# A change to a kernel

A Trainium2 kernel in Tile. Each change is traced through the code before it is run; then its result is given, and at the end why.

## The inputs

From the reference program:

~~~python
D_MODEL = 1024
BATCH = 1
SEQ = 1024
DEPTH = 1
PLE_DIM = 256
D_MIX = D_MODEL
RET_HEADS = 4
RET_HEAD_DIM = 128
RET_WIDTH = RET_HEADS * RET_HEAD_DIM
RET_CHUNK = 128
MLA_HEADS = 8
MLA_NOPE_DIM = 64
MLA_ROPE_DIM = 32
MLA_QK_DIM = MLA_NOPE_DIM + MLA_ROPE_DIM
MLA_V_DIM = 64
MLA_WIDTH = MLA_HEADS * MLA_V_DIM
MLA_Q_LORA = 384
MLA_KV_LORA = 256
Q_BLOCK = 128
IN_COLS = 4 * RET_WIDTH + MLA_Q_LORA + MLA_KV_LORA + MLA_ROPE_DIM
D_FF = ((8 * D_MODEL // 3 + 255) // 256) * 256
ROPE_BASE = 10000.0
EPS = 1e-6
kernel_name = "hybrid_retention_mla_parallel_heads"
_drawn_inputs = setup_inputs
def setup_inputs(seed: int = 0) -> dict:
    key = jax.random.key(seed)
    ks = jax.random.split(key, 24)
    L = DEPTH
    def nrm(k, shape, fan_in):
        return jax.random.normal(k, shape, jnp.float32) * (fan_in ** -0.5)
    def gain(k, shape):
        return 1.0 + 0.05 * jax.random.normal(k, shape, jnp.float32)
    return {
        "x": jax.random.normal(ks[0], (BATCH, SEQ, D_MODEL), jnp.float32),
        "p": jax.random.normal(ks[1], (DEPTH, BATCH, SEQ, PLE_DIM), jnp.float32),
        "positions": jnp.broadcast_to(jnp.arange(SEQ, dtype=jnp.int32)[None], (BATCH, SEQ)),
        "pre_mix_norm": gain(ks[2], (L, D_MODEL)),
        "w_in": nrm(ks[3], (L, D_MODEL, IN_COLS), D_MODEL),
        "ret_gn_w": gain(ks[4], (L, RET_WIDTH)),
        "mla_q_norm": gain(ks[5], (L, MLA_Q_LORA)),
        "w_uq": nrm(ks[6], (L, MLA_Q_LORA, MLA_HEADS * MLA_QK_DIM), MLA_Q_LORA),
        "mla_kv_norm": gain(ks[7], (L, MLA_KV_LORA)),
        "w_ukv": nrm(ks[8], (L, MLA_KV_LORA, MLA_HEADS * (MLA_NOPE_DIM + MLA_V_DIM)), MLA_KV_LORA),
        "w_o": nrm(ks[9], (L, D_MIX, D_MODEL), D_MIX),
        "post_mix_norm": gain(ks[10], (L, D_MODEL)),
        "pre_ffn_norm": gain(ks[11], (L, D_MODEL)),
        "w_gate": nrm(ks[12], (L, D_MODEL, D_FF), D_MODEL),
        "w_up": nrm(ks[13], (L, D_MODEL, D_FF), D_MODEL),
        "w_down": nrm(ks[14], (L, D_FF, D_MODEL), D_FF),
        "post_ffn_norm": gain(ks[15], (L, D_MODEL)),
        "w_ple_proj": nrm(ks[16], (L, PLE_DIM, D_MODEL), PLE_DIM),
        "ple_norm": gain(ks[17], (L, D_MODEL)),
        "w_ple_gate": nrm(ks[18], (L, D_MODEL, D_MODEL), D_MODEL),
        "b_ple_gate": 0.02 * jax.random.normal(ks[19], (L, D_MODEL), jnp.float32),
    }
def setup_inputs(seed=0):
    import zlib
    import numpy as np
    out = dict(_drawn_inputs(seed))
    spreads = {}
    factors = {'mla_q_norm': 6.877,
     'mla_kv_norm': 4.89,
     'ple_norm': 3.624,
     'b_ple_gate': 8.0,
     'ret_gn_w': 8.0}
    for name, (base, spread) in spreads.items():
        noise = np.random.default_rng([zlib.crc32(name.encode()), seed]).standard_normal(out[name].shape)
        drawn = base * np.exp(spread * noise) if base else spread * noise
        out[name] = __import__('jax').numpy.asarray(drawn.astype(out[name].dtype))
    for name, factor in factors.items():
        out[name] = (out[name] * factor).astype(out[name].dtype)
    return out
~~~

## The kernel

This version passes the check below. Parts that the changes do not touch are left out, as marked.

~~~python
import math
from contextlib import ExitStack
import numpy as np
import concourse.bass as bass
import concourse.tile as tile
from concourse import mybir
from concourse._compat import with_exitstack
F32 = mybir.dt.float32
F32R = mybir.dt.float32r
I32 = mybir.dt.int32
BF16 = mybir.dt.bfloat16
AF = mybir.ActivationFunctionType
ALU = mybir.AluOpType
PSUM = bass.MemoryType.PSUM
DRAM = bass.MemoryType.DRAM
P = 128
S = 1024
D = 1024
NT = S // P
EPS = 1e-6
RH, RD = 4, 128
NH, NOPE, ROPE, VD = 8, 64, 32, 64
QK = NOPE + ROPE
QL, KVL = 384, 256
AW = QL + KVL + ROPE
AC = AW // 2
DFF = 2816
NF = DFF // P
NQ = NF // 2
NSLOT = 8
AB = 3
PLE = 256
SC = 1.0 / math.sqrt(QK)
PACK = {"ident": P, "inv_m": ROPE // 2, "w_qn": 3, "w_kvn": 2, "inv_r": 1, "w_gn": RH, "xi": RH, "zeta": RH, "decay": RH}
def _f32(v):
    return float(np.float32(v))
def _pieces(v, bits, n):
    out = []
    for _ in range(n - 1):
        e = math.floor(math.log2(abs(v)))
        q = 2.0 ** (e - bits + 1)
        out.append(math.floor(v / q) * q)
        v -= out[-1]
    return out + [_f32(v)]
TWO_PI = _pieces(2.0 * math.pi, 11, 3)
MAGIC = 1.5 * 2.0**23
MAGIC_HI = MAGIC * 4096.0
PI_LO = float(np.nextafter(np.float32(math.pi), np.float32(0)))
@with_exitstack
def hybrid_layer(ctx: ExitStack, tc: tile.TileContext, a: dict, out: bass.AP):
    nc = tc.nc
    act, dve, pool, pe, sp = nc.scalar, nc.vector, nc.gpsimd, nc.tensor, nc.sync
    const = ctx.enter_context(tc.tile_pool(name="const", bufs=1))
    small = ctx.enter_context(tc.tile_pool(name="small", bufs=4))
    dram = ctx.enter_context(tc.tile_pool(name="dram", bufs=1, space=DRAM))
    ps = ctx.enter_context(tc.tile_pool(name="ps", bufs=2, space=PSUM))
    psf = ctx.enter_context(tc.tile_pool(name="psf", bufs=1, space=PSUM))
    def ps2(name):
        return ps.tile([P, 2 * 512], F32, tag="s", name=name)
    def ps1(name, tag="t"):
        return (ps if tag == "t" else psf).tile([P, 512], F32, tag=tag, name=name)
    def split(hi, lo, src, scale=None, sub=dve):
        if scale is None:
            act.copy(out=hi, in_=src)
            sub.tensor_tensor(out=lo, in0=src, in1=hi.bitcast(F32), op=ALU.subtract)
        else:
            act.activation(hi, src, AF.Copy, scale=scale)
            dve.scalar_tensor_tensor(
                out=lo, in0=src, scalar=scale, in1=hi.bitcast(F32), op0=ALU.mult, op1=ALU.subtract
            )
    def products(dst, terms):
        n = 3 * len(terms)
        m = 0
        for wh, wl, xh, xl in terms:
            for l, r in ((wh, xh), (wh, xl), (wl, xh)):
                pe.matmul(dst, l, r, start=(m == 0), stop=(m == n - 1))
                m += 1
    def pair(name):
        return (ring.tile([P, S], F32R, tag="hi", name=f"hi_{name}"), ring.tile([P, S], F32R, tag="lo", name=f"lo_{name}"))
    def slot(src, n=S, name="w", sub=dve, stage=None, hl=None):
        raw = (raws.tile([P, S], F32, tag="raw", name=f"raw_{name}") if stage is None else stage)[:, :n]
        sp.dma_start(out=raw if len(src.shape) == 2 else raw.rearrange("p (b n) -> p b n", b=src.shape[1]), in_=src)
        hi, lo = pair(name) if hl is None else hl
        split(hi[:, :n], lo[:, :n], raw, sub=sub)
        return hi[:, :n], lo[:, :n]
    def scoped(stack, name, bufs=1, **kw):
        return stack.enter_context(tc.tile_pool(name=name, bufs=bufs, reuse_waits="tile", **kw))
    def rsqrt(dst, src, scale):
        dve.tensor_scalar(out=dst, in0=src, scalar1=scale, scalar2=EPS, op0=ALU.mult, op1=ALU.add)
        n = dst.shape[-1]
        pool.tensor_tensor(out=dst, in0=dst, in1=mhalf[:, :n], op=ALU.pow)
    def bcast(stack_pool, src, name):
        t = stack_pool.tile([P, D], F32, name=name, bufs=1)
        sp.dma_start(out=t, in_=src.broadcast_to([P, D]))
        return t
    pack = const.tile([P, sum(PACK.values())], F32, name="pack")
    mhalf = const.tile([P, 32], F32, name="mhalf")
    pool.memset(mhalf, -0.5)
    views, off = {}, 0
    for name, n in PACK.items():
        views[name] = pack[:, off : off + n]
        off += n
    ident, inv, wq, wkv, invr, gnw, xi, zeta, decay = views.values()
    kd = [dram.tile([NH * NOPE, S], F32, name=f"kd{i}") for i in range(2)]
    qd = [dram.tile([NH * NOPE, S], F32, name=f"qd{i}") for i in range(2)]
    qrd = [dram.tile([NH * ROPE, S], F32, name=f"qrd{i}") for i in range(2)]
    krd = [dram.tile([ROPE, S], F32, name=f"krd{i}") for i in range(2)]
    vd = dram.tile([NH, P, NT, 2 * VD], F32, name="vd")
    md = dram.tile([RH, P, S], F32, name="md")
    hd = [dram.tile([P, D], F32, name=f"hd{t}") for t in range(NT)]
    ed = [dram.tile([P, D], F32, name=f"ed{t}") for t in range(NT)]
    od = [dram.tile([P, D], F32, name=f"od{t}") for t in range(NT)]
    mo = [dram.tile([P, S], F32, name=f"mo{k}") for k in range(4)]
    ld = [dram.tile([7, P, 512], F32, name=f"ld{q}") for q in range(NQ)]
    td = [dram.tile([4, P, 512], F32, name=f"td{q}") for q in range(NQ)]
    st1 = ExitStack()
    st_b = ExitStack()
    big0 = scoped(st1, "big0")
    big1 = scoped(st_b, "big1", side="right")
    bh, bl = [[(big0, big1)[c].tile([P, 4, S], F32R, name=f"{n}{c}") for c in range(2)] for n in ("bh", "bl")]
    def bx(k, cs):
        return bh[k // 4][:, k % 4, cs], bl[k // 4][:, k % 4, cs]
    raws = scoped(st1, "raws", 4)
    ring = scoped(st1, "ring", NSLOT)
    st2 = ExitStack()
    pv = scoped(st2, "pv")
    wpre = pv.tile([P, S], F32, tag="cmask", name="wpre")
    stk = ExitStack()
# ... lines 129 to 134 left out
    cq = pa.tile([P, NT, AW], F32, name="cq")
    def to_features(src, t, tags, bh, bl):
        ts = slice(t * P, (t + 1) * P)
        for c in range(2):
            pt = ps1("ptf", tags[c])
            for i in range(4):
                k = 4 * c + i
                pe.transpose(pt[:, i * P : (i + 1) * P], src[:, k * P : (k + 1) * P], ident)
            v = pt.rearrange("p (k n) -> p k n", k=4)
            split(bh[c][:, :, ts], bl[c][:, :, ts], v)
    def load_in(t):
        xt = pa.tile([P, D], F32, name="xt", bufs=2)
        sp.dma_start(out=xt, in_=a["x"][t * P : (t + 1) * P])
        return xt
    def norm_in(t, xt):
        ss = small.tile([P, 1], F32, name="ss")
        act.activation(cq[:, t, :512].bitcast(BF16), xt, AF.Square, accum_out=ss)
        rsqrt(ss, ss, 1.0 / D)
        dve.scalar_tensor_tensor(out=xt, in0=xt, scalar=ss, in1=wpre, op0=ALU.mult, op1=ALU.mult)
        to_features(xt, t, "tt", bh, bl)
    krt = tb.tile([P, NT, ROPE], F32, name="krt")
    xt = load_in(0)
    sp.dma_start(out=wpre, in_=a["w_pre"].broadcast_to([P, D]))
    sp.dma_start(out=pack, in_=a["pack"])
    norm_in(0, xt)
    wa = []
    for i in range(0, 16, AB):
        m = min(AB, 16 - i)
        stage = tabs.tile([P, S], F32, tag=["tcos", "tsin"][i // AB - 4], name=f"raw_a{i}") if i // AB >= 4 else None
# ... lines 164 to 166 left out
    def wa_of(n, k, c):
        i = 2 * k + c
        return wa[i // AB][n][:, (i % AB) * AC : (i % AB + 1) * AC]
# ... lines 170 to 183 left out
    for t in range(NT):
# ... lines 185 to 188 left out
        pt = ps2(f"pa{t}")
        ca, cb = pt[:, 0:AC], pt[:, 512 : 512 + AC]
        for c, dst in ((0, ca), (1, cb)):
# ... lines 192 to 198 left out
        sst = small.tile([P, 3], F32, name="sst")
        dst = cq[:, t, :]
# ... lines 201 to 205 left out
        fac = small.tile([P, 2], F32, name="fac")
# ... lines 207 to 211 left out
        act.copy(out=krt[:, t, :], in_=cb[:, QL - AC + KVL : AC])
    RA, HR = RD // 2, ROPE // 2
    posi = tb.tile([P, NT], I32, name="posi")
    sp.dma_start(out=posi, in_=a["pos"])
    posf = tb.tile([P, NT], F32, name="posf")
    dve.tensor_copy(out=posf, in_=posi)
    angm, sin, cos = [tb.tile([P, NT, HR], F32, name=n) for n in ("angm", "msin", "mcos")]
# ... lines 219 to 225 left out
    mc = tb.tile([P, NT, ROPE], F32, name="mc")
    ms = tb.tile([P, NT, ROPE], F32, name="ms")
# ... lines 228 to 231 left out
    kr = tb.tile([P, NT, ROPE], F32, name="kr")
    kr2 = tb.tile([P, NT, ROPE], F32, name="kr2")
# ... lines 234 to 239 left out
    for hf in range(2):
# ... lines 241 to 250 left out
    def stage():
        stages.append([pq0, pq][len(stages) % 2])
        return [stages[-1].tile([P, S], F32R, name=n) for n in ("sth", "stl")]
    def store(dst, hl, rows):
        for d, s in zip(dst, hl):
            sp.dma_start(out=d, in_=s[:rows].bitcast(F32))
    hl = stage()
    pt = ps2("pkr")
# ... lines 259 to 263 left out
        pt = ps2(f"pk{j}")
        for hf in range(2):
# ... lines 266 to 272 left out
    def gate_early(h, tag):
        w = slot(a["w_rqkg"][h, 2], name=f"r{h}2")
        early[h] = pv.tile([P, S], F32, tag=tag, name=f"g{h}")
        for hf in range(2):
            cs = slice(hf * 512, (hf + 1) * 512)
            pt = ps1("pge")
            products(pt, [(w[0][:, k * P : (k + 1) * P], w[1][:, k * P : (k + 1) * P], *bx(k, cs)) for k in range(8)])
            act.copy(out=early[h][:, cs], in_=pt)
    gate_early(0, "va")
    for t in range(NT):
        pt = ps1("pv", "of"[t % 2])
        ts = slice(t * P, (t + 1) * P)
        products(pt, [(ct[3 + k][0][:, ts], ct[3 + k][1][:, ts], wkvs[k][0][:, 512:], wkvs[k][1][:, 512:]) for k in range(2)])
        vs = pq.tile([P, NH, 2 * VD], F32R, name="vs", bufs=2)
        split(vs[:, :, :VD], vs[:, :, VD:], pt.rearrange("p (h d) -> p h d", h=NH))
        sp.dma_start(out=vd[:, :, t, :].rearrange("h p d -> p h d"), in_=vs.bitcast(F32))
    wqs = [slot(a["w_uq"][k], 768, name=f"q{k}") for k in range(3)]
    for j in range(NH // 2):
        pt = ps2(f"pq{j}")
        for hf in range(2):
# ... lines 293 to 299 left out
    qr = pq.tile([P, NT, NH * ROPE], F32, name="qr")
    for u in range(NT // 2):
        pt = ps1("pqr", "of"[u % 2])
# ... lines 303 to 307 left out
        q2 = pq.tile([P, 2, NH * ROPE], F32, name="q2", bufs=2)
# ... lines 309 to 321 left out
        pt = ps2("pqt")
# ... lines 323 to 327 left out
    posb = raws.tile([P, S], I32, tag="raw", name="posb")[:, :H2]
    for i in range(2):
        sp.dma_start(out=posb[i * RA : (i + 1) * RA], in_=a["pos_row"][:, i * H2 : (i + 1) * H2].broadcast_to([RA, H2]))
    scr = [raws.tile([P, S], F32, tag="raw", name=f"scr{i}") for i in range(2)]
# ... lines 332 to 336 left out
    tcos, tsin = [tabs.tile([P, S], F32, tag=n, name=n) for n in ("tcos", "tsin")]
    for i in range(2):
        hs, cs = slice(i * RA, (i + 1) * RA), slice(i * H2, (i + 1) * H2)
        for dst, top, bot in ((tcos, rcos, rcos), (tsin, rsin, nsin)):
            sp.dma_start(out=dst[:RA, cs], in_=top[hs])
            sp.dma_start(out=dst[RA:, cs], in_=bot[hs])
    st_a.close()
    pr = scoped(stk, "pr", 2)
    tri = pr.tile([P, P], F32, name="tri", bufs=1)
    sp.dma_start(out=tri, in_=a["tri"])
    g_ret = [1.0 - 2.0 ** (-5.0 - h) for h in range(RH)]
    pending = None
    for j in range(RH // 2):
        wv = [slot(a["w_rv"][j, c], name=f"v{j}{c}") for c in range(2)]
        vt = pr.tile([P, NT, 2 * RD], F32, name="vt", bufs=1)
        for u in range(NT // 2):
            pt = ps1("prv", "of"[u % 2])
            for i in range(2):
                t = 2 * u + i
                ts = slice(t * P, (t + 1) * P)
                products(pt[:, i * 256 : (i + 1) * 256],
                         [(*bx(k, ts),
                           wv[k // 4][0][:, (k % 4) * 256 : (k % 4 + 1) * 256],
                           wv[k // 4][1][:, (k % 4) * 256 : (k % 4 + 1) * 256]) for k in range(8)])
# ... lines 361 to 363 left out
        for hh in range(2):
            h = 2 * j + hh
            wk = [slot(a["w_rqkg"][h, n], name=f"r{h}{n}") for n in range(2 if h in early else 3)]
            def proj(n, hf, dst):
                cs = slice(hf * 512, (hf + 1) * 512)
                products(dst, [(wk[n][0][:, k * P : (k + 1) * P], wk[n][1][:, k * P : (k + 1) * P],
                                *bx(k, cs)) for k in range(8)])
            rprev = None
            for hf in range(2):
# ... lines 373 to 376 left out
                qk = pr.tile([P, S], F32, name="qk")
                t2 = pr.tile([P, S], F32, name="rt", bufs=1)
                def v(ap, rows=slice(0, P)):
                    return ap[rows].rearrange("p (a n) -> p a n", a=2)
                def tab(ap, rows=slice(0, P)):
                    return ap[rows, cs].unsqueeze(1).broadcast_to([rows.stop - rows.start, 2, 512])
                top, bot = slice(0, 64), slice(64, P)
# ... lines 384 to 393 left out
                sg = pr.tile([P, 512], F32, name="sg")
# ... lines 395 to 399 left out
                sT = pr.tile([P, 4, P], F32, name="sT")
# ... lines 401 to 406 left out
                kz = pr.tile([P, 512], F32, name="kz")
# ... lines 408 to 413 left out
                for c in range(4):
# ... lines 415 to 417 left out
                    rn = pr.tile([P, P], F32, name="rn", bufs=7)
# ... lines 419 to 425 left out
                def finish(h=h, hh=hh, hf=hf, vt=vt, qT=qT, sT=sT, rs=rs, sg=sg):
# ... lines 427 to 433 left out
                    st = small.tile([P, 4, 6], F32, name="gst")
                    mv = small.tile([P, 4, 2], F32, name="gmv")
# ... lines 436 to 440 left out
                    f = small.tile([P, 4], F32, name="gf")
# ... lines 442 to 445 left out
                    gn = pr.tile([P, 512], F32, name="gn")
                    for c in range(4):
                        c1 = slice(c * P, (c + 1) * P)
                        dve.tensor_scalar(out=gn[:, c1], in0=py[:, c1], scalar1=mv[:, c, 0:1], scalar2=f[:, c : c + 1],
                                          op0=ALU.subtract, op1=ALU.mult)
                    pgt = ps1("pgt")
                    for c in range(4):
                        c1 = slice(c * P, (c + 1) * P)
                        pe.transpose(pgt[:, c1], gn[:, c1], ident)
                    dve.scalar_tensor_tensor(out=gn, in0=pgt, scalar=gnw[:, h : h + 1], in1=sg, op0=ALU.mult, op1=ALU.mult)
                    sp.dma_start(out=md[h][:, cs], in_=gn)
# ... lines 457 to 459 left out
        pending()
        pending = None
    va = pv.tile([P, NT, 2 * VD], F32R, tag="va", name="va")
    cmask = pv.tile([P, S], F32, tag="cmask", name="cmask")
    sp.dma_start(out=cmask, in_=a["cmask"])
    stk.close()
    def operand(nope, rope, h, nm):
        hl = pair(nm)
        for i in range(2):
            sp.dma_start(out=hl[i][:NOPE].bitcast(F32), in_=nope[i][h * NOPE : (h + 1) * NOPE])
            sp.dma_start(out=hl[i][NOPE:QK].bitcast(F32), in_=rope[i])
        return [t[:QK] for t in hl]
    def heads(h):
        return operand(kd, krd, h, f"k{h}") + operand(qd, [r[h * ROPE : (h + 1) * ROPE] for r in qrd], h, f"q{h}")
    first = heads(0)
    def product_to(dst, lhs, rhs, copy):
        for t in range(NT):
            ts = slice(t * P, (t + 1) * P)
            e = raws.tile([P, S], F32, tag="raw", name="fill")
            for c in range(2):
                cs = slice(c * 512, (c + 1) * 512)
                pt = ps1("fill", (yield))
                products(pt, [(l[0][:, ts], l[1][:, ts], r[0][:, cs], r[1][:, cs]) for l, r in zip(lhs, rhs)])
                copy(out=e[:, cs], in_=pt)
            sp.dma_start(out=dst[t], in_=e)
    def advance(gen, tag, n):
        for _ in range(n):
            try:
                gen.send(tag)
            except StopIteration:
                return
    wp = [slot(a["w_pp"][k], name=f"pp{k}") for k in range(2)]
    pt_ = [slot(a["pT"][k], name=f"pt{k}") for k in range(2)]
    gen = product_to(ed, pt_, wp, act.copy)
# ... lines 494 to 499 left out
    for h in range(NH):
        kh_, kl_, qh, ql = heads(h) if h else first
        if h == 2:
            for k in range(RH):
                raw = raws.tile([P, S], F32, tag="raw", name=f"mr{k}")
# ... lines 505 to 511 left out
        if h == 1:
            vb = pm.tile([P, NT, 2 * VD], F32R, name="vb", bufs=1)
        vt = va if h % 2 == 0 else vb
        sp.dma_start(out=vt.bitcast(F32), in_=vd[h])
        for gg in range(2):
            cs = slice(gg * 512, (gg + 1) * 512)
            po = ps1("po", "of"[gg] if h >= 3 else "o")
            for g in (2 * gg, 2 * gg + 1):
                pb = []
                sc = ps2("sc") if g < 2 else None
                for i in (2 * g, 2 * g + 1):
# ... lines 523 to 534 left out
                    nm = small.tile([P, 1], F32, name="nm")
# ... lines 536 to 538 left out
                    pr_ = pm.tile([P, S], F32, name="pr", bufs=5)
                    rs = small.tile([P, 1], F32, name="rs")
                    act.activation(pr_[:, :n].rearrange("p (c n) -> p c n", c=nc_), sv, AF.Exp, bias=nm, scale=-1.0,
                                   accum_out=rs)
                    ri = small.tile([P, 1], F32, name="ri")
# ... lines 544 to 547 left out
                for jj in range(g + 1):
# ... lines 549 to 552 left out
                    for m, (kk, qq) in enumerate(blk):
                        pe.transpose(pt[:, m * P : (m + 1) * P], pb[qq][:, kk * P : (kk + 1) * P], ident)
                    nn = len(blk) * P
                    th = pm.tile([P, 512], F32R, name="th", bufs=4)[:, :nn]
                    tl = pm.tile([P, 512], F32R, name="tl", bufs=4)[:, :nn]
                    split(th, tl, pt[:, :nn])
                    off = (g % 2) * 256
                    for kk in (2 * jj, 2 * jj + 1):
                        if kk < last:
                            src, dst = slice((kk % 2) * 256, (kk % 2) * 256 + 256), slice(off, off + 256)
                        else:
                            src, dst = slice(256, 384), slice(off + 128, off + 256)
                        pe.matmul(po[:, dst], vt[:, kk, :], th[:, src], start=(kk == 0), stop=False)
                        pe.matmul(po[:, dst], vt[:, kk, :], tl[:, src], start=False, stop=(kk == last))
            if h >= 2:
                advance(gen, "fo"[gg], (2, 1)[gg])
            os_ = pm.tile([P, 512], F32, name="os")
            rows = slice((h % 2) * 64, (h % 2) * 64 + 64)
            act.copy(out=os_[rows], in_=po[64:])
            dve.tensor_tensor(out=os_[rows], in0=po[:64], in1=os_[rows], op=ALU.add)
            sp.dma_start(out=mo[h // 2][rows, cs], in_=os_[rows])
        if h == 4:
            wo2 = [slot(a["w_o"][4 + k], name=f"o{4 + k}", hl=(bh[1][:, k, :], bl[1][:, k, :])) for k in range(4)]
    act.activation(small.tile([P, 1], F32, name="warm", bufs=1), rs, AF.Silu)
    advance(gen, "f", 2 * NT)
    st2.close()
    st3.close()
    st1.close()
    HALF = 512
    B11, B21, B22, T1, T2, T3, T4 = range(7)
    st_x = ExitStack()
    px = scoped(st_x, "px")
    xh, xl = [px.tile([P, 7, 4, HALF], F32R, name=n) for n in ("xh", "xl")]
    graw = scoped(st_x, "graw", 2)
    st3 = ExitStack()
    p3 = scoped(st3, "p3", 2)
    wpm = bcast(p3, a["w_post"], "wpm")
    wpf = bcast(p3, a["w_pref"], "wpf")
    def combos(t1, t2, t3, t4, b11, b12, b21, b22, eng):
        eng.tensor_tensor(out=t1, in0=b12, in1=b11, op=ALU.subtract)
        eng.tensor_tensor(out=t2, in0=b22, in1=t1, op=ALU.subtract)
        eng.tensor_tensor(out=t3, in0=b22, in1=b12, op=ALU.subtract)
        eng.tensor_tensor(out=t4, in0=b21, in1=t2, op=ALU.subtract)
    nblk = 0
    def to_operand(i, j, src):
        nonlocal nblk
        pt = ps1("ptx", "tfto"[nblk % 4])
        nblk += 1
        for k in range(4):
            pe.transpose(pt[:, k * P : (k + 1) * P], src[:, k * P : (k + 1) * P], ident)
        js = slice(j * P, (j + 1) * P)
        split(xh[:, i, :, js], xl[:, i, :, js], pt.rearrange("p (k n) -> p k n", k=4))
    even = None
    for t in range(NT):
        ts = slice(t * P, (t + 1) * P)
        mix, ht = [p3.tile([P, D], F32, name=n, bufs=3) for n in ("mix", "ht")]
        mt = p3.tile([P, 4, P], F32, name="mt", bufs=1)
        mh, ml = [p3.tile([P, 4, P], F32R, name=n) for n in ("mh", "ml")]
        for k in range(4):
            sp.dma_start(out=mt[:, k, :], in_=mo[k][:, ts])
        sp.dma_start(out=mix, in_=od[t])
        sp.dma_start(out=ht, in_=a["x"][ts])
        split(mh, ml, mt)
        pt = ps2("po3")
        for c in range(2):
            cs = slice(c * 512, (c + 1) * 512)
            products(pt[:, cs], [(mh[:, k, :], ml[:, k, :], wo2[k][0][:, cs], wo2[k][1][:, cs]) for k in range(4)])
        dve.tensor_tensor(out=mix, in0=pt, in1=mix, op=ALU.add)
        ss = small.tile([P, 1], F32, name="s3")
        act.activation(p3.tile([P, D], BF16, name="junk", bufs=1), mix, AF.Square, accum_out=ss)
        rsqrt(ss, ss, 1.0 / D)
        dve.scalar_tensor_tensor(out=mix, in0=mix, scalar=ss, in1=wpm, op0=ALU.mult, op1=ALU.mult)
        dve.tensor_tensor(out=ht, in0=ht, in1=mix, op=ALU.add)
        sp.dma_start(out=hd[t], in_=ht)
        ss = small.tile([P, 1], F32, name="s3")
        act.activation(p3.tile([P, D], BF16, name="junk", bufs=1), ht, AF.Square, accum_out=ss)
        rsqrt(ss, ss, 1.0 / D)
        dve.scalar_tensor_tensor(out=mix, in0=ht, scalar=ss, in1=wpf, op0=ALU.mult, op1=ALU.mult)
        j = t // 2
        lo_, hi_ = slice(0, HALF), slice(HALF, D)
        if t % 2 == 0:
            even = (mix, ht)
            to_operand(B11, j, mix[:, lo_])
            to_operand(B21, j, mix[:, hi_])
        else:
            e, he = even
            combos(he[:, lo_], he[:, hi_], ht[:, lo_], ht[:, hi_], e[:, lo_], mix[:, lo_], e[:, hi_], mix[:, hi_], pool)
            to_operand(B22, j, mix[:, hi_])
            for i, src in ((T2, he[:, hi_]), (T1, he[:, lo_]), (T3, ht[:, lo_]), (T4, ht[:, hi_])):
                to_operand(i, j, src)
    st_b.close()
    st3.close()
    st_g = ExitStack()
    gs = scoped(st_g, "gs", 3)
    gsl = scoped(st_g, "gsl", 4)
    gev = scoped(st_g, "gev", 1)
    gga = scoped(st_g, "gga", 2)
    def raw_quads(src, name):
        r = graw.tile([P, 4, HALF], F32, tag="w", name=f"raw_{name}")
        sp.dma_start(out=r, in_=src)
        return r
    def sums():
        return gs.tile([P, 3, HALF], F32, tag="s", name="sums")
    def halves(src, n, name):
        hi, lo = [gsl.tile([P, 2, HALF], F32R, tag=h, name=f"{h}_{name}")[:, :n] for h in ("gh", "gl")]
        split(hi, lo, src)
        return [(hi[:, i], lo[:, i]) for i in range(n)]
    def gate_up_weights(name, q):
        r = raw_quads(a[name][q], name)
        s = sums()
        pool.tensor_tensor(out=s[:, 1], in0=r[:, 2], in1=r[:, 3], op=ALU.add)
        pool.tensor_tensor(out=s[:, 0], in0=s[:, 1], in1=r[:, 0], op=ALU.subtract)
        pool.tensor_tensor(out=s[:, 2], in0=r[:, 1], in1=s[:, 0], op=ALU.subtract)
        pool.tensor_tensor(out=r[:, 2], in0=r[:, 0], in1=r[:, 2], op=ALU.subtract)
        yield from halves(r[:, 0:2], 2, name)
        s2, s1 = halves(s[:, 0:2], 2, name)
        yield s2
        yield s1
        s3, a22 = halves(r[:, 2:4], 2, name)
        yield s3
        yield from halves(s[:, 2:3], 1, name)
        yield a22
    ORDER = ((B11, 0), (B21, 1), (T2, 0), (T1, 1), (T3, 0), (B22, 1), (T4, 0))
    def block_products(name, q):
        pt = ps2("gu")
        banks = pt[:, :HALF], pt[:, HALF:]
        fresh = [True, True, False, True, False, False, False]
        for n, (wh, wl) in enumerate(gate_up_weights(name, q)):
            i, b = ORDER[n]
            m = 0
            for k in range(4):
                ks = slice(k * P, (k + 1) * P)
                for l, r in ((wh, xh), (wh, xl), (wl, xh)):
                    pe.matmul(banks[b], l[:, ks], r[:, i, k, :], start=(fresh[n] and m == 0), stop=(m == 11),
                              skip_group_check=True)
                    m += 1
            yield banks[b]
    def blocks(name, q, use):
        s1, u2, s5 = [gev.tile([P, HALF], F32, name=n, bufs=(2 if n == "s1" else 1)) for n in ("s1", "u2", "s5")]
        g = block_products(name, q)
        act.copy(out=s1, in_=next(g))
        dve.tensor_tensor(out=s1, in0=next(g), in1=s1, op=ALU.add)
        use(0, s1)
        act.copy(out=u2, in_=next(g))
        act.copy(out=s5, in_=next(g))
        dve.tensor_tensor(out=s5, in0=next(g), in1=s5, op=ALU.add)
        use(3, s5)
        dve.tensor_tensor(out=u2, in0=next(g), in1=u2, op=ALU.add)
        use(1, u2)
        use(2, next(g))
    KEPT = (0, 2, 1, 3)
    for q in range(NQ):
        ga = gga.tile([P, 4, HALF], F32, name="ga")
        def gate(b, v):
            act.activation(ga[:, KEPT[b]], v, AF.Silu)
        def up(b, v):
            (dve if b == 2 else pool).tensor_tensor(out=ga[:, KEPT[b]], in0=v, in1=ga[:, KEPT[b]], op=ALU.mult)
        blocks("w_gate", q, gate)
        blocks("w_up", q, up)
        s = sums()
        pool.tensor_tensor(out=s[:, 1], in0=ga[:, 2], in1=ga[:, 3], op=ALU.add)
        pool.tensor_tensor(out=s[:, 0], in0=s[:, 1], in1=ga[:, 0], op=ALU.subtract)
        pool.tensor_tensor(out=s[:, 2], in0=ga[:, 1], in1=s[:, 0], op=ALU.subtract)
        pool.tensor_tensor(out=ga[:, 2], in0=ga[:, 0], in1=ga[:, 2], op=ALU.subtract)
        sp.dma_start(out=ld[q][0:4].rearrange("i p n -> p i n"), in_=ga)
        sp.dma_start(out=ld[q][4:7].rearrange("i p n -> p i n"), in_=s)
        r = raw_quads(a["w_down"][q], "d")
        s = sums()
        combos(s[:, 0], s[:, 1], r[:, 1], r[:, 2], r[:, 0], r[:, 1], r[:, 2], r[:, 3], pool)
        sp.dma_start(out=td[q][0:2].rearrange("i p n -> p i n"), in_=s[:, 0:2])
        sp.dma_start(out=td[q][2:4].rearrange("i p n -> p i n"), in_=r[:, 1:3])
    st_g.close()
    st_x.close()
    st5 = ExitStack()
    pacc = scoped(st5, "pacc")
    acc = [pacc.tile([P, D], F32, name=f"acc{t}") for t in range(NT)]
    ph = scoped(st5, "ph")
    gh, gl = [[ph.tile([P, 4, S], F32R, name=f"{n}{c}") for c in range(2)] for n in ("h2h", "h2l")]
    wpo = bcast(ph, a["w_postf"], "wpo")
    wpl = bcast(ph, a["w_plen"], "wpl")
    bg = bcast(ph, a["b_pg"], "bg")
    draw = scoped(st5, "draw", 5)
    dring = scoped(st5, "dring", 9)
    def dslot(srcs, name, sub=dve):
        n = len(srcs)
        raw = draw.tile([P, D], F32, tag="raw", name=f"raw_{name}")
        for i, src in enumerate(srcs):
            sp.dma_start(out=raw[:, i * (D // n) : (i + 1) * (D // n)] if n > 1 else raw[:, : src.shape[-1]], in_=src)
        m = sum(src.shape[-1] for src in srcs)
        hi, lo = [dring.tile([P, D], F32R, tag=h, name=f"{h}_{name}")[:, :m] for h in ("dh", "dl")]
        split(hi, lo, raw[:, :m], sub=sub)
        return hi, lo
    def wd_quad(i):
        return lambda q: a["w_down"][q][:, i, :]
    def td_quad(i):
        return lambda q: td[q][i]
    bank_b = [ps1("db", n) for n in "ttfo"]
    bank_a2 = [ps2("da") for _ in range(2)]
    bank_a = [bank_a2[j // 2][:, (j % 2) * HALF : (j % 2 + 1) * HALF] for j in range(4)]
    def down(li, rhs, banks, fresh):
        for c in range(0, NQ, 2):
            qs = range(c, min(c + 2, NQ))
            lh, ll = dslot([ld[q][li] for q in qs], "l")
            rh, rl = dslot([rhs(q) for q in qs], "r")
            for n, q in enumerate(qs):
                for j in range(4):
                    ls = slice(n * HALF + j * P, n * HALF + (j + 1) * P)
                    rs_ = slice(n * HALF, (n + 1) * HALF)
                    for m, (l, r) in enumerate(((lh, rh), (lh, rl), (ll, rh))):
                        pe.matmul(banks[j], l[:, ls], r[:, rs_], start=(fresh and q == 0 and m == 0),
                                  stop=(q == NQ - 1 and m == 2), skip_group_check=True)
    def residual(t):
        ts = slice(t * P, (t + 1) * P)
        h1 = draw.tile([P, D], F32, tag="raw", name="h1")
        sp.dma_start(out=h1, in_=hd[t])
        ss = small.tile([P, 1], F32, name="s5")
        act.activation(ph.tile([P, D], BF16, name="junk"), acc[t], AF.Square, accum_out=ss)
        rsqrt(ss, ss, 1.0 / D)
        dve.scalar_tensor_tensor(out=acc[t], in0=acc[t], scalar=ss, in1=wpo, op0=ALU.mult, op1=ALU.mult)
        dve.tensor_tensor(out=acc[t], in0=acc[t], in1=h1, op=ALU.add)
    d1, d2 = slice(0, HALF), slice(HALF, D)
    down(0, wd_quad(0), bank_b, True)
    for j in range(4):
        act.copy(out=acc[2 * j][:, d1], in_=bank_b[j])
    down(1, wd_quad(2), bank_a, True)
    for j in range(4):
        dve.tensor_tensor(out=acc[2 * j][:, d1], in0=bank_a[j], in1=acc[2 * j][:, d1], op=ALU.add)
    down(4, td_quad(1), bank_b, False)
    for j in range(4):
        act.copy(out=acc[2 * j][:, d2], in_=bank_b[j])
    down(5, td_quad(0), bank_a, True)
    for j in range(4):
        act.copy(out=acc[2 * j + 1][:, d2], in_=bank_a[j])
    down(6, wd_quad(3), bank_a, False)
    for j in range(4):
        dve.tensor_tensor(out=acc[2 * j][:, d2], in0=bank_a[j], in1=acc[2 * j][:, d2], op=ALU.add)
    down(2, td_quad(2), bank_b, False)
    for j in range(4):
        dve.tensor_tensor(out=acc[2 * j + 1][:, d2], in0=bank_b[j], in1=acc[2 * j + 1][:, d2], op=ALU.add)
    for j in range(4):
        residual(2 * j)
    def features(t):
        ts = slice(t * P, (t + 1) * P)
        pt = ps2("ptg")
        for k in range(8):
            pe.transpose(pt[:, k * P : (k + 1) * P], acc[t][:, k * P : (k + 1) * P], ident)
        for c in range(2):
            split(gh[c][:, :, ts], gl[c][:, :, ts], pt[:, c * 512 : (c + 1) * 512].rearrange("p (k n) -> p k n", k=4))
    for j in range(4):
        features(2 * j)
    down(3, td_quad(3), bank_b, False)
    for j in range(4):
        act.copy(out=acc[2 * j + 1][:, d1], in_=bank_b[j])
    wg = [dslot([a["w_pg"][k]], f"pg{k}", sub=pool) for k in range(8)]
    order = [0, 2, 4, 6, 1, 3, 5, 7]
    for n, t in enumerate(order):
        ts = slice(t * P, (t + 1) * P)
        if n < 4:
            residual(2 * n + 1)
            features(2 * n + 1)
        et = draw.tile([P, D], F32, tag="raw", name="et")
        sp.dma_start(out=et, in_=ed[t])
        ss = small.tile([P, 1], F32, name="s6")
        act.activation(ph.tile([P, D], BF16, name="junk"), et, AF.Square, accum_out=ss)
        rsqrt(ss, ss, 1.0 / D)
        dve.scalar_tensor_tensor(out=et, in0=et, scalar=ss, in1=wpl, op0=ALU.mult, op1=ALU.mult)
        pt = ps2("pg")
        for c in range(2):
            cs = slice(c * 512, (c + 1) * 512)
            products(pt[:, cs], [(gh[k // 4][:, k % 4, ts], gl[k // 4][:, k % 4, ts], wg[k][0][:, cs], wg[k][1][:, cs]) for k in range(8)])
        z = draw.tile([P, D], F32, tag="raw", name="z")
        for c in range(2):
            cs = slice(c * 512, (c + 1) * 512)
            dve.tensor_tensor(out=z[:, cs], in0=pt[:, cs], in1=bg[:, cs], op=ALU.add)
            act.activation(z[:, cs], z[:, cs], AF.Sigmoid)
            dve.tensor_tensor(out=z[:, cs], in0=z[:, cs], in1=et[:, cs], op=ALU.mult)
# ... lines 829 to 858 left out
    def cols(v, n):
        return c(v.reshape(n, P).T)
    def ff(w):
        return c(w.reshape(2, 4, P, NQ, 2, P).transpose(3, 2, 4, 0, 1, 5)).reshape(NQ, P, 4, 512)
# ... lines 863 to 873 left out
def kernel(**inputs):
# ... lines 875 to 879 left out
    arrays, args = {}, {}
    for name, v in host.items():
        arrays[f"in_{name}"] = v
        args[name] = nc.dram_tensor(f"in_{name}", v.shape, mybir.dt.from_np(v.dtype), kind="ExternalInput").ap()
    out = nc.dram_tensor("out_0", (S, D), F32, kind="ExternalOutput").ap()
# ... lines 885 to 889 left out
~~~

## The check

Each version is built for the chip and then run in the instruction-level simulator with its race detector on. The run must end, and the outputs must be finite and agree with the reference within bounds. A version can fail by a data race, a semaphore race, a deadlock, NaN or inf, wrong values, a read of memory that it has not written, or a refusal by the build. The simulator fills memory that was never written with NaN and refuses most reads of bytes that still belong to an earlier tile. Tile gives a tile its slot at its first write; tiles of one tag take their slots in the order in which the code first writes them, while other ready work may be reordered; a deadlock over slots is found when the kernel is built.

## Change 1, to the kernel above

~~~diff
--- before.py
+++ after.py
@@ -1,3 +1,4 @@
+import collections
 import math
 from contextlib import ExitStack
 import numpy as np
@@ -83,6 +84,11 @@
         hi, lo = pair(name) if hl is None else hl
         split(hi[:, :n], lo[:, :n], raw, sub=sub)
         return hi[:, :n], lo[:, :n]
+    def combos(t1, t2, t3, t4, b11, b12, b21, b22, eng):
+        eng.tensor_tensor(out=t1, in0=b12, in1=b11, op=ALU.subtract)
+        eng.tensor_tensor(out=t2, in0=b22, in1=t1, op=ALU.subtract)
+        eng.tensor_tensor(out=t3, in0=b22, in1=b12, op=ALU.subtract)
+        eng.tensor_tensor(out=t4, in0=b21, in1=t2, op=ALU.subtract)
     def scoped(stack, name, bufs=1, **kw):
         return stack.enter_context(tc.tile_pool(name=name, bufs=bufs, reuse_waits="tile", **kw))
     def rsqrt(dst, src, scale):
@@ -110,7 +116,7 @@
     hd = [dram.tile([P, D], F32, name=f"hd{t}") for t in range(NT)]
     ed = [dram.tile([P, D], F32, name=f"ed{t}") for t in range(NT)]
     od = [dram.tile([P, D], F32, name=f"od{t}") for t in range(NT)]
-    mo = [dram.tile([P, S], F32, name=f"mo{k}") for k in range(4)]
+    mo = [dram.tile([P, 4, P], F32, name=f"mo{t}") for t in range(NT)]
     ld = [dram.tile([7, P, 512], F32, name=f"ld{q}") for q in range(NQ)]
     td = [dram.tile([4, P, 512], F32, name=f"td{q}") for q in range(NQ)]
     st1 = ExitStack()
@@ -344,6 +350,16 @@
     pr = scoped(stk, "pr", 2)
     tri = pr.tile([P, P], F32, name="tri", bufs=1)
     sp.dma_start(out=tri, in_=a["tri"])
+    def down_sums(q):
+        r1, r2, s = [raws.tile([P, S], F32, tag="raw", name=n) for n in ("wd1", "wd2", "wds")]
+        sp.dma_start(out=r1, in_=a["w_down"][q][:, 0:2, :].rearrange("p i n -> p (i n)"))
+        sp.dma_start(out=r2, in_=a["w_down"][q][:, 2:4, :].rearrange("p i n -> p (i n)"))
+        c0, c1 = slice(0, 512), slice(512, S)
+        combos(s[:, c0], s[:, c1], r1[:, c1], r2[:, c0], r1[:, c0], r1[:, c1], r2[:, c0], r2[:, c1], pool)
+        sp.dma_start(out=td[q][0:2].rearrange("i p n -> p i n"), in_=s.rearrange("p (i n) -> p i n", i=2))
+        sp.dma_start(out=td[q][2], in_=r1[:, c1])
+        sp.dma_start(out=td[q][3], in_=r2[:, c0])
+    down_q = 0
     g_ret = [1.0 - 2.0 ** (-5.0 - h) for h in range(RH)]
     pending = None
     for j in range(RH // 2):
@@ -457,6 +473,10 @@
                 if pending is not None:
                     pending()
                 pending = finish
+                for _ in range(2 if h < 2 and hf else 1):
+                    if down_q < NQ:
+                        down_sums(down_q)
+                        down_q += 1
         pending()
         pending = None
     va = pv.tile([P, NT, 2 * VD], F32R, tag="va", name="va")
@@ -565,12 +585,13 @@
                         pe.matmul(po[:, dst], vt[:, kk, :], th[:, src], start=(kk == 0), stop=False)
                         pe.matmul(po[:, dst], vt[:, kk, :], tl[:, src], start=False, stop=(kk == last))
             if h >= 2:
-                advance(gen, "fo"[gg], (2, 1)[gg])
+                advance(gen, "fo"[gg], (2, 1)[gg] if h < 6 else 1 - gg)
             os_ = pm.tile([P, 512], F32, name="os")
             rows = slice((h % 2) * 64, (h % 2) * 64 + 64)
             act.copy(out=os_[rows], in_=po[64:])
             dve.tensor_tensor(out=os_[rows], in0=po[:64], in1=os_[rows], op=ALU.add)
-            sp.dma_start(out=mo[h // 2][rows, cs], in_=os_[rows])
+            for i in range(4):
+                sp.dma_start(out=mo[4 * gg + i][rows, h // 2, :], in_=os_[rows, i * P : (i + 1) * P])
         if h == 4:
             wo2 = [slot(a["w_o"][4 + k], name=f"o{4 + k}", hl=(bh[1][:, k, :], bl[1][:, k, :])) for k in range(4)]
     act.activation(small.tile([P, 1], F32, name="warm", bufs=1), rs, AF.Silu)
@@ -583,16 +604,10 @@
     st_x = ExitStack()
     px = scoped(st_x, "px")
     xh, xl = [px.tile([P, 7, 4, HALF], F32R, name=n) for n in ("xh", "xl")]
-    graw = scoped(st_x, "graw", 2)
     st3 = ExitStack()
     p3 = scoped(st3, "p3", 2)
     wpm = bcast(p3, a["w_post"], "wpm")
     wpf = bcast(p3, a["w_pref"], "wpf")
-    def combos(t1, t2, t3, t4, b11, b12, b21, b22, eng):
-        eng.tensor_tensor(out=t1, in0=b12, in1=b11, op=ALU.subtract)
-        eng.tensor_tensor(out=t2, in0=b22, in1=t1, op=ALU.subtract)
-        eng.tensor_tensor(out=t3, in0=b22, in1=b12, op=ALU.subtract)
-        eng.tensor_tensor(out=t4, in0=b21, in1=t2, op=ALU.subtract)
     nblk = 0
     def to_operand(i, j, src):
         nonlocal nblk
@@ -602,16 +617,15 @@
             pe.transpose(pt[:, k * P : (k + 1) * P], src[:, k * P : (k + 1) * P], ident)
         js = slice(j * P, (j + 1) * P)
         split(xh[:, i, :, js], xl[:, i, :, js], pt.rearrange("p (k n) -> p k n", k=4))
-    even = None
-    for t in range(NT):
-        ts = slice(t * P, (t + 1) * P)
-        mix, ht = [p3.tile([P, D], F32, name=n, bufs=3) for n in ("mix", "ht")]
-        mt = p3.tile([P, 4, P], F32, name="mt", bufs=1)
+    tiles = {}
+    lo_, hi_ = slice(0, HALF), slice(HALF, D)
+    def project(t):
+        mt = p3.tile([P, 4, P], F32, name="mt")
+        sp.dma_start(out=mt, in_=mo[t])
+        mix, ht = [p3.tile([P, D], F32, name=n, bufs=4) for n in ("mix", "ht")]
+        sp.dma_start(out=mix, in_=od[t])
+        sp.dma_start(out=ht, in_=a["x"][t * P : (t + 1) * P])
         mh, ml = [p3.tile([P, 4, P], F32R, name=n) for n in ("mh", "ml")]
-        for k in range(4):
-            sp.dma_start(out=mt[:, k, :], in_=mo[k][:, ts])
-        sp.dma_start(out=mix, in_=od[t])
-        sp.dma_start(out=ht, in_=a["x"][ts])
         split(mh, ml, mt)
         pt = ps2("po3")
         for c in range(2):
@@ -628,99 +642,118 @@
         act.activation(p3.tile([P, D], BF16, name="junk", bufs=1), ht, AF.Square, accum_out=ss)
         rsqrt(ss, ss, 1.0 / D)
         dve.scalar_tensor_tensor(out=mix, in0=ht, scalar=ss, in1=wpf, op0=ALU.mult, op1=ALU.mult)
+        tiles[t] = (mix, ht)
+    def operands(t):
         j = t // 2
-        lo_, hi_ = slice(0, HALF), slice(HALF, D)
+        mix, ht = tiles[t]
         if t % 2 == 0:
-            even = (mix, ht)
             to_operand(B11, j, mix[:, lo_])
             to_operand(B21, j, mix[:, hi_])
         else:
-            e, he = even
+            e, he = tiles[t - 1]
             combos(he[:, lo_], he[:, hi_], ht[:, lo_], ht[:, hi_], e[:, lo_], mix[:, lo_], e[:, hi_], mix[:, hi_], pool)
             to_operand(B22, j, mix[:, hi_])
             for i, src in ((T2, he[:, hi_]), (T1, he[:, lo_]), (T3, ht[:, lo_]), (T4, ht[:, hi_])):
                 to_operand(i, j, src)
+    for t in range(NT):
+        project(t)
+        if t >= 2:
+            operands(t - 2)
     st_b.close()
+    operands(NT - 2)
+    operands(NT - 1)
     st3.close()
     st_g = ExitStack()
+    graw = scoped(st_g, "graw", 2, side="right")
+    gsl = scoped(st_g, "gsl", 4, side="right")
     gs = scoped(st_g, "gs", 3)
-    gsl = scoped(st_g, "gsl", 4)
     gev = scoped(st_g, "gev", 1)
     gga = scoped(st_g, "gga", 2)
-    def raw_quads(src, name):
-        r = graw.tile([P, 4, HALF], F32, tag="w", name=f"raw_{name}")
-        sp.dma_start(out=r, in_=src)
-        return r
-    def sums():
-        return gs.tile([P, 3, HALF], F32, tag="s", name="sums")
-    def halves(src, n, name):
-        hi, lo = [gsl.tile([P, 2, HALF], F32R, tag=h, name=f"{h}_{name}")[:, :n] for h in ("gh", "gl")]
-        split(hi, lo, src)
-        return [(hi[:, i], lo[:, i]) for i in range(n)]
-    def gate_up_weights(name, q):
-        r = raw_quads(a[name][q], name)
-        s = sums()
+    mats = [(name, q) for q in range(NQ) for name in ("w_gate", "w_up")]
+    raw, sums, parts, bank, part_sums, act_out = {}, {}, {}, {}, {}, {}
+    def load(m):
+        name, q = mats[m]
+        raw[m] = graw.tile([P, 4, HALF], F32, tag="w", name=f"raw_{name}")
+        sp.dma_start(out=raw[m], in_=a[name][q])
+    def weight_sums(m):
+        r = raw[m]
+        s = sums[m] = gs.tile([P, 3, HALF], F32, tag="s", name="sums")
         pool.tensor_tensor(out=s[:, 1], in0=r[:, 2], in1=r[:, 3], op=ALU.add)
         pool.tensor_tensor(out=s[:, 0], in0=s[:, 1], in1=r[:, 0], op=ALU.subtract)
+        pool.tensor_tensor(out=r[:, 2], in0=r[:, 0], in1=r[:, 2], op=ALU.subtract)
         pool.tensor_tensor(out=s[:, 2], in0=r[:, 1], in1=s[:, 0], op=ALU.subtract)
-        pool.tensor_tensor(out=r[:, 2], in0=r[:, 0], in1=r[:, 2], op=ALU.subtract)
-        yield from halves(r[:, 0:2], 2, name)
-        s2, s1 = halves(s[:, 0:2], 2, name)
-        yield s2
-        yield s1
-        s3, a22 = halves(r[:, 2:4], 2, name)
-        yield s3
-        yield from halves(s[:, 2:3], 1, name)
-        yield a22
-    ORDER = ((B11, 0), (B21, 1), (T2, 0), (T1, 1), (T3, 0), (B22, 1), (T4, 0))
-    def block_products(name, q):
-        pt = ps2("gu")
-        banks = pt[:, :HALF], pt[:, HALF:]
-        fresh = [True, True, False, True, False, False, False]
-        for n, (wh, wl) in enumerate(gate_up_weights(name, q)):
-            i, b = ORDER[n]
-            m = 0
-            for k in range(4):
-                ks = slice(k * P, (k + 1) * P)
-                for l, r in ((wh, xh), (wh, xl), (wl, xh)):
-                    pe.matmul(banks[b], l[:, ks], r[:, i, k, :], start=(fresh[n] and m == 0), stop=(m == 11),
-                              skip_group_check=True)
-                    m += 1
-            yield banks[b]
-    def blocks(name, q, use):
-        s1, u2, s5 = [gev.tile([P, HALF], F32, name=n, bufs=(2 if n == "s1" else 1)) for n in ("s1", "u2", "s5")]
-        g = block_products(name, q)
-        act.copy(out=s1, in_=next(g))
-        dve.tensor_tensor(out=s1, in0=next(g), in1=s1, op=ALU.add)
-        use(0, s1)
-        act.copy(out=u2, in_=next(g))
-        act.copy(out=s5, in_=next(g))
-        dve.tensor_tensor(out=s5, in0=next(g), in1=s5, op=ALU.add)
-        use(3, s5)
-        dve.tensor_tensor(out=u2, in0=next(g), in1=u2, op=ALU.add)
-        use(1, u2)
-        use(2, next(g))
+    def weight_part(m, p):
+        src = (raw[m][:, 0:2], sums[m][:, 0:2] if p == 1 else None, raw[m][:, 2:4], sums[m][:, 2:3] if p == 3 else None)[p]
+        n = src.shape[1]
+        hi, lo = [gsl.tile([P, 2, HALF], F32R, tag=h, name=f"{h}_{mats[m][0]}")[:, :n] for h in ("gh", "gl")]
+        split(hi, lo, src)
+        parts[m, p] = hi, lo
+    ORDER = ((B11, 0, 0, 0), (B21, 1, 0, 1), (T2, 0, 1, 0), (T1, 1, 1, 1), (T3, 0, 2, 0), (B22, 1, 3, 0), (T4, 0, 2, 1))
     KEPT = (0, 2, 1, 3)
-    for q in range(NQ):
-        ga = gga.tile([P, 4, HALF], F32, name="ga")
-        def gate(b, v):
-            act.activation(ga[:, KEPT[b]], v, AF.Silu)
-        def up(b, v):
-            (dve if b == 2 else pool).tensor_tensor(out=ga[:, KEPT[b]], in0=v, in1=ga[:, KEPT[b]], op=ALU.mult)
-        blocks("w_gate", q, gate)
-        blocks("w_up", q, up)
-        s = sums()
+    def use(m, b, v):
+        name, q = mats[m]
+        dst = act_out[q][:, KEPT[b]]
+        if name == "w_gate":
+            act.activation(dst, v, AF.Silu)
+        else:
+            dve.tensor_tensor(out=dst, in0=v, in1=dst, op=ALU.mult)
+    def product(m, n):
+        name, q = mats[m]
+        i, b, p, at = ORDER[n]
+        if n == 0:
+            pt = ps2("gu")
+            bank[m] = pt[:, :HALF], pt[:, HALF:]
+            if name == "w_gate":
+                act_out[q] = gga.tile([P, 4, HALF], F32, name="ga")
+        dst = bank[m][b]
+        hi, lo = parts[m, p]
+        x = 0
+        for k in range(4):
+            ks = slice(k * P, (k + 1) * P)
+            for l, r in ((hi, xh), (hi, xl), (lo, xh)):
+                pe.matmul(dst, l[:, at, ks], r[:, i, k, :], start=(n in (0, 1, 3) and x == 0), stop=(x == 11),
+                          skip_group_check=True)
+                x += 1
+        s = part_sums.setdefault(m, {})
+        if n in (0, 2, 3):
+            nm = {0: "s1", 2: "u2", 3: "s5"}[n]
+            s[nm] = gev.tile([P, HALF], F32, name=nm, bufs=(2 if n == 0 else 1))
+            act.copy(out=s[nm], in_=dst)
+        elif n == 6:
+            use(m, 2, dst)
+        else:
+            nm, blk = {1: ("s1", 0), 4: ("s5", 3), 5: ("u2", 1)}[n]
+            dve.tensor_tensor(out=s[nm], in0=dst, in1=s[nm], op=ALU.add)
+            use(m, blk, s[nm])
+    def down_operands(q):
+        ga = act_out[q]
+        s = gs.tile([P, 3, HALF], F32, tag="s", name="dsums")
         pool.tensor_tensor(out=s[:, 1], in0=ga[:, 2], in1=ga[:, 3], op=ALU.add)
         pool.tensor_tensor(out=s[:, 0], in0=s[:, 1], in1=ga[:, 0], op=ALU.subtract)
         pool.tensor_tensor(out=s[:, 2], in0=ga[:, 1], in1=s[:, 0], op=ALU.subtract)
         pool.tensor_tensor(out=ga[:, 2], in0=ga[:, 0], in1=ga[:, 2], op=ALU.subtract)
         sp.dma_start(out=ld[q][0:4].rearrange("i p n -> p i n"), in_=ga)
         sp.dma_start(out=ld[q][4:7].rearrange("i p n -> p i n"), in_=s)
-        r = raw_quads(a["w_down"][q], "d")
-        s = sums()
-        combos(s[:, 0], s[:, 1], r[:, 1], r[:, 2], r[:, 0], r[:, 1], r[:, 2], r[:, 3], pool)
-        sp.dma_start(out=td[q][0:2].rearrange("i p n -> p i n"), in_=s[:, 0:2])
-        sp.dma_start(out=td[q][2:4].rearrange("i p n -> p i n"), in_=r[:, 1:3])
+    nmat = len(mats)
+    steps = [(0, 0), (0, 1), (1, 0), (1, 1)] + [(m, n) for m in (0, 1) for n in range(2, 7)]
+    steps += [(m, n) for m in range(2, nmat) for n in range(7)]
+    at_step = {mn: i for i, mn in enumerate(steps)}
+    todo = collections.defaultdict(list)
+    def when(i, rank, f, *args):
+        todo[max(i, 0)].append((rank, f, args))
+    for m in range(nmat):
+        first = {0: at_step[m, 0], 1: at_step[m, 2], 2: at_step[m, 4], 3: at_step[m, 5]}
+        for p, i in first.items():
+            when(i - 3, 2, weight_part, m, p)
+        when(first[0] - 5, 1, weight_sums, m)
+        when(0 if m < 2 else at_step[m - 2, 4] - 2, 0 if m < 2 else 3, load, m)
+    for i, (m, n) in enumerate(steps):
+        for _, f, args in sorted(todo[i], key=lambda x: x[0]):
+            f(*args)
+        product(m, n)
+        if m % 2 == 0 and m and n == 1:
+            down_operands(m // 2 - 1)
+    down_operands(NQ - 1)
     st_g.close()
     st_x.close()
     st5 = ExitStack()
@@ -728,11 +761,8 @@
     acc = [pacc.tile([P, D], F32, name=f"acc{t}") for t in range(NT)]
     ph = scoped(st5, "ph")
     gh, gl = [[ph.tile([P, 4, S], F32R, name=f"{n}{c}") for c in range(2)] for n in ("h2h", "h2l")]
-    wpo = bcast(ph, a["w_postf"], "wpo")
-    wpl = bcast(ph, a["w_plen"], "wpl")
-    bg = bcast(ph, a["b_pg"], "bg")
-    draw = scoped(st5, "draw", 5)
-    dring = scoped(st5, "dring", 9)
+    draw = scoped(st5, "draw", 5, side="right")
+    dring = scoped(st5, "dring", 9, side="right")
     def dslot(srcs, name, sub=dve):
         n = len(srcs)
         raw = draw.tile([P, D], F32, tag="raw", name=f"raw_{name}")
@@ -777,6 +807,9 @@
     down(1, wd_quad(2), bank_a, True)
     for j in range(4):
         dve.tensor_tensor(out=acc[2 * j][:, d1], in0=bank_a[j], in1=acc[2 * j][:, d1], op=ALU.add)
+    wpo = bcast(ph, a["w_postf"], "wpo")
+    wpl = bcast(ph, a["w_plen"], "wpl")
+    bg = bcast(ph, a["b_pg"], "bg")
     down(4, td_quad(1), bank_b, False)
     for j in range(4):
         act.copy(out=acc[2 * j][:, d2], in_=bank_b[j])
@@ -804,12 +837,12 @@
     for j in range(4):
         act.copy(out=acc[2 * j + 1][:, d1], in_=bank_b[j])
     wg = [dslot([a["w_pg"][k]], f"pg{k}", sub=pool) for k in range(8)]
-    order = [0, 2, 4, 6, 1, 3, 5, 7]
-    for n, t in enumerate(order):
+    for j in range(4):
+        residual(2 * j + 1)
+    for n, t in enumerate([0, 2, 4, 6, 1, 3, 5, 7]):
         ts = slice(t * P, (t + 1) * P)
-        if n < 4:
-            residual(2 * n + 1)
-            features(2 * n + 1)
+        if n >= 2 and n < 6:
+            features(2 * n - 3)
         et = draw.tile([P, D], F32, tag="raw", name="et")
         sp.dma_start(out=et, in_=ed[t])
         ss = small.tile([P, 1], F32, name="s6")
~~~

### Trace

1. The diff in order.
   - `import collections`; `combos` moves up unchanged.
   - `mo` becomes eight DRAM tiles `[P, 4, P]`, one per token tile.
   - `down_sums(q)` is new: three `raws` tiles of tag `raw`, `w_down[q]` in, `td[q]` out. It is called from the retention loop under the counter `down_q`.
   - `advance` gets smaller counts for h = 6 and 7, and `os_` goes out in four DMAs.
   - The post-attention loop splits into `project(t)` and `operands(t)`; `mix`/`ht` get 4 bufs, `mt` gets 2; `st_b` closes earlier.
   - `graw` and `gsl` move to the right side. Gate/up becomes a step list with `load`, `weight_sums`, `weight_part`, `product` and `down_operands`. The writes of `td` there are removed.
   - `draw` and `dring` move right; the broadcasts move later; the last loop regroups `residual` and `features`.

2. `mo` layout. The write is `mo[4 * gg + i][rows, h // 2, :]` from `os_[rows, i * P : (i + 1) * P]`. For h=0, gg=0, i=0 it fills rows 0-63 of block 0 of `mo[0]`; h=1 fills rows 64-127; h=7, gg=1, i=3 fills rows 64-127 of block 3 of `mo[7]`. All 8 x 2 x 4 writes cover eight tiles of four blocks. `mt` reads `mo[t]` with block k equal to `h // 2`, the earlier meaning of `mt[:, k, :]`. The layouts agree.

3. Fill generator. Does it still finish? Sends: 3 each for h = 2 to 5 gives 12, plus 1 each for h = 6 and 7 gives 14. The 16 half-tiles are completed by `advance(gen, "f", 2 * NT)`, which comes before `st2.close()`. At h == 4, where `wo2` overwrites `bh[1]`, the send count is the same as before. Lines 505-511, which make and prime the generator of `od`, are left out. Every `od[t]` is completed before `project` reads it, given the priming the old code needed as well.

4. `down_sums` arithmetic. `s[:, c0]` = r1 high - r1 low, which is b12 - b11; `s[:, c1]` = b22 - t1; `r1[:, c1]` = b22 - b12, in place after its last use as b12; `r2[:, c0]` = b21 - t2. They go to `td[q][0]`, `[1]`, `[2]`, `[3]`, the same four values the removed block stored. Operands are SBUF fp32 on GpSimd, which is legal. Three of four `raw` slots are held, and each write of the third depends only on the first two, so no slot cycle forms within the call.

5. Does `down_sums` run for each q? The constants: `DFF = 2816`, `NF = 22`, `NQ = 11`, so `td` has entries 0 to 10. The call site stands inside `for hf in range(2)` inside `for hh in range(2)` inside `for j in range(RH // 2)`, with `range(2 if h < 2 and hf else 1)`.
   - h=0: hf=0 one call (q 0), hf=1 two calls (q 1, 2).
   - h=1: hf=0 one call (q 3), hf=1 two calls (q 4, 5).
   - h=2: one call each (q 6, 7).
   - h=3: one call each (q 8, 9).
   
   After the loops `down_q` is 10. That is 8 trips plus 2 extras, against 11 needed. The guard `down_q < NQ` never cuts anything off. After `pending()` nothing in the diff calls `down_sums` again.

6. Does anything else write `td[10]`? The gate/up loop formerly did `sp.dma_start(out=td[q][0:2]...` and `td[q][2:4]` for every q. Both lines are removed, and `down_operands` writes only `ld[q]`. The readers remain: `down(4, td_quad(1), bank_b, False)`, `down(5, td_quad(0), ...)`, `down(2, td_quad(2), ...)` and `down(3, td_quad(3), ...)`. In `down`, c runs 0, 2, ..., 10; the last trip has `qs = range(10, 11)` and loads `td[10][1]` into a `draw` tile. Those DRAM bytes have no writer, so this is a read of never-written memory. The split and the matmuls would then spread it into four banks.

7. Remaining places: `project`/`operands`. At t=5, tiles 2 to 5 are live, four of four bufs; `operands(3)` is issued before `project(6)` needs tile 2's slot. `wo2` is last read in `project(7)`, before `st_b.close()`. This closes.

8. Gate/up steps. Steps 0-3 are (0,0), (0,1), (1,0), (1,1); (0,2)-(0,6) are 4-8; (1,2)-(1,6) are 9-13; then (m,n) is at 7m+n.
   - `graw`, 2 bufs: `load(2)` is at step 4, after part (0,2) at 3; `load(3)` is at 9, after part (1,2) at 8.
   - `gsl`, 4 bufs, in order (0,0), (1,0), (0,1), (0,2), (0,3), (1,1), (1,2), (1,3): (1,3) at step 9 needs one free slot, and (0,3), last used by product (0,5) at 7, and (0,2), last used by product (0,6) at 8, are both done by then. In steady state p0 of m+1 at 7m+4 takes p0's slot, last used at 7m+1; p2 at 7m+8 follows 7m+6.
   - `gs`, 3 bufs: dsums 0 after step 15 takes sums 0, last read at 4; sums 3 at 16 takes sums 1, last read at 9.
   
   No slot is requested before its last reader is in the program.

9. Gate/up values. `ORDER` pairs T2 with sums 0, T1 with sums 1, T3 with raw 2, B22 with sums 2 and T4 with raw 3, as the old generator yielded. Start flags at n in (0, 1, 3) match `fresh`. Matrices 0 and 1 interleave in separate two-bank tiles, so a start of one cannot clear the other's written bits, since the Trainium skill page on PSUM limits that clearing to one bank and the quadrants written. `down_operands` runs for q 0-9 at even m from 2 to 20, and the closing call gives q 10, so `ld` is complete.

10. Tail. `wpo`, `wpl` and `bg` are written before `residual(0)` reads `wpo`. `features(1, 3, 5, 7)` come at n = 2 to 5; t=1 is used at n=4, after `features(1)` at n=2, and t=7 at n=7 after n=5. Eight `wg` pairs fit in nine slots.

11. Weighing. The rotated schedule and the layouts hold. The missing eleventh call is certain on every schedule: `td[10]` has readers and no writer. It is met first as a read of unwritten memory when `down(4, ...)` reaches q = 10; NaN in the output would be only its consequence.

Verdict before the run: it reads memory that it has not written, or goes out of bounds (chance of passing: 3 in 100).

### Result

The version produced NaN or inf.

~~~text
NonfiniteError: td10_135 has 65536 nan elements, 100%
~~~

## Trying a fix

Steps 5 and 6 found this fault: ten down_sums calls leave td[10] unwritten. The message's td10 is that tile; its 65536 elements are one 128 x 512 block, all NaN. The repair must supply the eleventh call, which a second call in h=2's last half gives.

~~~diff
--- before.py
+++ after.py
@@ -474,5 +474,5 @@
                     pending()
                 pending = finish
-                for _ in range(2 if h < 2 and hf else 1):
+                for _ in range(2 if h < 3 and hf else 1):
                     if down_q < NQ:
                         down_sums(down_q)
~~~

The count becomes 3 + 3 + 3 + 2 = 11, so q runs 0 to 10 and every block of td[10] gets its writer. The extra call reuses the four raw slots as the double calls for h=0 and h=1 do, and adds no space. The tail after down(4) may not have been exercised yet, but its order and slot counts hold on reading. The left-out lines remain a small risk. Chance of passing: 91 in 100.

The patched version passed the check.

The pass confirms that one more call was the only thing this check still refused. It is a cure: `td[10]` gets its four blocks written, and the moved sums, layouts and rotated steps stay; it was not run on a chip. The order of the q stays the same; q 8 and 9 come one trip of the `hf` loop earlier, and q 10 is new. A call after the closing `pending()` would be another place to mend, not tried.

## Why change 1 failed

The deciding rule is in the code: each `td[q]` that `down` reads needs a write, for q from 0 to `NQ - 1`. Before the change the loop `for q in range(NQ):` wrote `td[q]` in its own body, so the count could not fall short.

A chip would be harmed too. It has no NaN fill, but the products would take whatever bytes that DRAM held; not run.

The trace in hindsight. The cause was right. Step 5 decided it by the count of calls, and step 6 by the search for another writer. Step 11 ranked this as a read of unwritten memory, and the checker reported it by its NaN fill at the DRAM tile itself, before any output.

Step 3 rested on left-out lines for creating and priming the generators. The failing result alone does not settle the `mo` layout, the pool moves or the rotated schedule. The patched version keeps them all and changes only the call count, so in the simulator they hold.

To carry over. When work indexed by one loop is moved into another loop under a counter and a guard, sum the calls over every trip and compare with the number of items the readers use. The guard `down_q < NQ` stops an excess, never a shortfall.
